# A change to a kernel

A Trainium2 kernel in Tile. Each change is traced through the code before it is run; then its result is given, and at the end why.

## The inputs

From the reference program:

~~~python
D_MODEL = 1024
BATCH = 1
SEQ = 256
DEPTH = 1
EPS = 1e-6
HEAD_DIM = 64
ROPE_THETA = 10000.0
NSA_HEADS = 8
NSA_KV_GROUPS = 2
NSA_GROUP = NSA_HEADS // NSA_KV_GROUPS
NSA_WIDTH = NSA_HEADS * HEAD_DIM
KV_WIDTH = NSA_KV_GROUPS * HEAD_DIM
CMP_BLOCK = 32
CMP_STRIDE = 16
CMP_HIDDEN = 128
SEL_BLOCK = 64
SEL_TOPK = 16
WINDOW = 512
Q_CHUNK = 32
FORCE_BONUS = 1000.0
HGRN_HEADS = 4
HGRN_EXPAND = 128
HGRN_HEAD_V = 128
HGRN_WIDTH = HGRN_HEADS * HGRN_EXPAND
HGRN_V_WIDTH = HGRN_HEADS * HGRN_HEAD_V
HGRN_CHUNK = 32
PEER_HEADS = 8
PEER_NKEYS = 128
PEER_NEXPERTS = PEER_NKEYS * PEER_NKEYS
PEER_QDIM = 256
PEER_TOPK = 16
PEER_TOK_CHUNK = 128
IN_SPLITS = (NSA_WIDTH, KV_WIDTH, KV_WIDTH, KV_WIDTH, KV_WIDTH, KV_WIDTH, KV_WIDTH, 3 * NSA_HEADS, HGRN_WIDTH, HGRN_WIDTH, HGRN_V_WIDTH, HGRN_V_WIDTH, 2 * D_MODEL)
IN_COLS = NSA_WIDTH + 6 * KV_WIDTH + 3 * NSA_HEADS + 2 * HGRN_WIDTH + 2 * HGRN_V_WIDTH + 2 * D_MODEL
kernel_name = 'nsa_hgrn2_peer_hybrid_block'
~~~

The reference program's inputs, by name, type and shape:

~~~text
x: float32 [1, 256, 1024]
c: float32 [1, 1024]
w_ada: float32 [1, 1024, 6144]
b_ada: float32 [1, 6144]
g_mix: float32 [1, 1024]
g_ffn: float32 [1, 1024]
w_in: float32 [1, 1024, 5400]
cmp_pos_k: float32 [1, 32, 64]
cmp_pos_v: float32 [1, 32, 64]
w_ck1: float32 [1, 2048, 128]
w_ck2: float32 [1, 128, 64]
w_cv1: float32 [1, 2048, 128]
w_cv2: float32 [1, 128, 64]
hgrn_lb_logits: float32 [2, 512]
hgrn_out_norm: float32 [1, 128]
w_branch: float32 [1, 2, 512, 1024]
w_out: float32 [1, 1024, 1024]
w_peer_q: float32 [1, 1024, 2048]
peer_sub_keys: float32 [1, 2, 8, 128, 128]
peer_u: float32 [1, 16384, 1024]
peer_v: float32 [1, 16384, 1024]
g_final: float32 [1024]
~~~

## The kernel

This version passes the check below. Parts that the changes do not touch are left out, as marked.

~~~python
from contextlib import ExitStack, nullcontext
from itertools import chain
import numpy as np
import concourse.bass as bass
import concourse.tile as tile
from concourse import mybir
from concourse._compat import with_exitstack
from concourse.masks import make_identity
F32 = mybir.dt.float32
F32R = mybir.dt.float32r
BF = mybir.dt.bfloat16
F16 = mybir.dt.float16
U32 = mybir.dt.uint32
AF = mybir.ActivationFunctionType
OP = mybir.AluOpType
AX = mybir.AxisListType
P = 128
D = 1024
T = 256
ND = D // P
NT = T // P
# ... lines 22 to 27 stand in the diff
NG = 2
# ... lines 29 to 37 stand in the diff
_o = 0
for _n, _w in (("c", 8), ("b", 48), ("gm", 8), ("gf", 8), ("ng", 1), ("lb", 8), ("pk", 16), ("pv", 16),
               ("ck2", 64), ("cv2", 64)):
    _SMALL[_n] = (_o, _w)
    _o += _w
NSMALL = _o
_CONST = {}
_o = 0
for _n, _w in (("cos", 128), ("sin", 128)):
# ... lines 47 to 50 left out
def ap_of(t, offset, dims):
    return bass.AP(tensor=t.tensor, offset=t.offset + offset, ap=[list(t.ap[0])] + dims)
@with_exitstack
def hybrid_block(ctx: ExitStack, tc: tile.TileContext, A):
    nc = tc.nc
    base = ctx.enter_context(tc.tile_pool(name="base", bufs=1))
    stream = ctx.enter_context(tc.tile_pool(name="stream", bufs=4))
    psum = ctx.enter_context(tc.tile_pool(name="psum", bufs=2, space=bass.MemoryType.PSUM))
    pre = ExitStack()
    pp = pre.enter_context(tc.tile_pool(name="pre", bufs=1))
    def ahead_of(name):
        return tc.high_priority(AHEAD[name]) if name in AHEAD else nullcontext()
    def load(src):
        r = stream.tile([P, WMAX], F32, name="raw", bufs=4)
        r = r[:, :src.shape[-1]]
        nc.sync.dma_start(r, src)
        return r
    def split_into(hi, lo, src, hook=None):
        nc.scalar.copy(hi, src)
        trail = lambda: nc.vector.tensor_tensor(lo, src, hi.bitcast(F32), op=OP.subtract)
        (hook or (lambda t: t()))(trail)
    def split_raw(r, into=None, hook=None):
        n = r.shape[-1]
        if into is not None:
            split_into(into[0], into[1], r, hook)
            return into
        hi = stream.tile([P, WMAX], F32R, name="hi", tag="hl", bufs=HL)[:, :n]
        lo = stream.tile([P, WMAX], F32R, name="lo", tag="hl", bufs=HL)[:, :n]
        split_into(hi, lo, r, hook)
        return hi, lo
    def split(src):
        with ahead_of("split"):
            return split_raw(load(src))
    def mm(out, l, r, start, stop):
        nc.tensor.matmul(out, l, r, start=start, stop=stop, skip_group_check=True)
    def mm3(out, lh, ll, rh, rl, start, stop):
        mm(out, lh, rh, start, False)
        mm(out, lh, rl, False, False)
        mm(out, ll, rh, False, stop)
    def pa(name):
        return psum.tile([P, 512], F32, name=name, tag="a", bufs=2)
    def ps(name):
        return psum.tile([P, 512], F32, name=name, tag="s", bufs=2)
    def py(name):
        return psum.tile([P, 512], F32, name=name, tag="y", bufs=4)
    small = base.tile([P, NSMALL], F32, name="small")
    nc.sync.dma_start(small, A["small"])
    S = {n: small[:, o:o + w] for n, (o, w) in _SMALL.items()}
    xT = base.tile([P, ND, T], F32, name="xT")
    for b in range(2):
        nc.sync.dma_start(xT[:, 4 * b:4 * b + 4], A["x"][:, 4 * b:4 * b + 4])
    const = pp.tile([P, NCONST], F32, name="const")
    C = {n: const[:, o:o + w] for n, (o, w) in _CONST.items()}
    ident = base.tile([P, P], F32, name="ident")
    make_identity(nc, ident)
    ones = base.tile([P, P], F32, name="ones")
    nc.vector.memset(ones, 1.0)
    warm = base.tile([P, 1], F32, name="warm")
    epsc = base.tile([P, 1], F32, name="epsc")
    nc.vector.memset(epsc, EPS)
    reset = pp.tile([P, T], F32, name="reset")
# ... lines 112 to 128 stand in the diff
            ada_sum(k, j)
            yield
        nc.vector.tensor_tensor(mod[:, k], mod[:, k], S["b"][:, k * ND:(k + 1) * ND], op=OP.add)
        if k == 4:
            nc.vector.scalar_tensor_tensor(modA[:, 1], mod[:, k], 1.0, S["gf"], op0=OP.add, op1=OP.mult)
    def advance(it, n=1):
        for _ in range(n):
            next(it, None)
    def rsqrt_start(r, ms, sums, scale):
        nc.vector.tensor_scalar(ms, sums, scale, EPS, op0=OP.mult, op1=OP.add)
        nc.scalar.activation(r, sums, AF.Abs_reciprocal_sqrt, bias=epsc, scale=scale)
    def rsqrt_step(r, ms, t):
        nc.vector.tensor_tensor(t, r, r, op=OP.mult)
        nc.vector.scalar_tensor_tensor(t, t, -0.5, ms, op0=OP.mult, op1=OP.mult)
        nc.vector.scalar_tensor_tensor(r, t, 1.5, r, op0=OP.add, op1=OP.mult)
    def rsqrt_to(r, ms, t, sums, scale):
        rsqrt_start(r, ms, sums, scale)
        rsqrt_step(r, ms, t)
    def rsqrt(pool, sums, n, scale, name, tag, bufs):
        ms, r, t = (pool.tile([P, n], F32, name=name + k, tag=tag, bufs=bufs) for k in "mrt")
        rsqrt_to(r, ms, t, sums, scale)
        return r
    def preload(func, after=None):
        nc.scalar.activation(warm, ones[:, 0:1] if after is None else after, func)
    ms_ = tc.manual_schedule()
    ms_.__enter__()
    pss = ps("ssq")
    nc.scalar.activation(cs, S["c"], AF.Sigmoid)
    nc.vector.tensor_tensor(cs, cs, S["c"], op=OP.mult)
    pcr = [py("pcr").rearrange("p (j q) -> p j q", j=4) for b in range(2)]
    for dt in range(ND):
        mm(pcr[dt // 4][:, dt % 4], cs[:, dt:dt + 1].to_broadcast([P, P]), ident, True, True)
    lbt = S["lb"].rearrange("p (r h) -> p r h", r=2)
    lb = base.tile([P, 6, 4], F32, name="lbw")
    nc.vector.tensor_tensor(lb[:, 2], lbt[:, 0], lbt[:, 1], op=OP.max)
    nc.vector.tensor_tensor(lb[:, 3], lbt[:, 0], lb[:, 2], op=OP.subtract)
    nc.vector.tensor_tensor(lb[:, 4], lbt[:, 1], lb[:, 2], op=OP.subtract)
    nc.scalar.activation(lb[:, 3:5], lb[:, 3:5], AF.Exp)
    preload(AF.Abs_reciprocal_sqrt)
    for b in range(2):
        nc.scalar.copy(crow[:, 512 * b:512 * b + 512], pcr[b].rearrange("p j q -> p (j q)"))
    xr = pp.tile([P, ND, T], F32, name="xr", tag="y8", bufs=2)
    for b in range(2):
        x4 = xT[:, 4 * b:4 * b + 4]
        nc.vector.tensor_tensor(xr[:, 4 * b:4 * b + 4], x4, x4, op=OP.mult)
        nc.vector.tensor_tensor(xr[:, 4 * b:4 * b + 2], xr[:, 4 * b:4 * b + 2], xr[:, 4 * b + 2:4 * b + 4], op=OP.add)
        for dt in range(4 * b, 4 * b + 2):
            mm(pss[:, :T], ones, xr[:, dt], dt == 0, dt == 5)
    hh = base.tile([P, ND, T], F32R, name="hh", tag="H", bufs=2)
    hl = base.tile([P, ND, T], F32R, name="hlo", tag="H", bufs=2)
    bg = base.tile([P, ND], F32, name="bg")
    nc.vector.scalar_tensor_tensor(bg, S["b"][:, ND:2 * ND], 1.0, S["gm"], op0=OP.add, op1=OP.mult)
    room = [pp.tile([P, 8, 512], F32, name="wf", tag="mg"), pp.tile([P, 4, 512], F32, name="wf2", tag="y8", bufs=2)]
    room += [pp.tile([P, 2, 512], F32, name="wf3", tag="p4", bufs=3) for i in range(3)]
    room = [t[:, i] for t in room for i in range(t.shape[1])]
    of = [(pa if i < 2 else py)("col").rearrange("p (a c) -> p a c", a=2) for i in range(2 * NG)]
    def f_some(j):
        for i in range(4 * NG):
            w = room[NG * j + i // 4][:, i % 4 * P:i % 4 * P + P]
            mm(of[i // 2][:, i % 2], w, xr[:, j], j == 0 and i % 2 == 0, j == ND - 1)
    def remainder(j):
        nc.vector.tensor_tensor(hl[:, j], xr[:, j], hh[:, j].bitcast(F32), op=OP.subtract)
    for j in range(ND):
        col = slice(j, j + 1)
        ada_sum(1, j)
# ... lines 194 to 231 left out
    ada = chain(ada_col(2), ada_col(4), ada_col(3))
    def tform(w, out, rh=None, rl=None):
        wh, wl = w
        rh, rl = (hh, hl) if rh is None else (rh, rl)
        for dt in range(ND):
            c = slice(dt * P, (dt + 1) * P)
            mm(out, wh[:, c], rh[:, dt], dt == 0, False)
            mm(out, wh[:, c], rl[:, dt], False, False)
        for dt in range(ND):
            c = slice(dt * P, (dt + 1) * P)
            mm(out, wl[:, c], rh[:, dt], False, dt == ND - 1)
    def rowform(src, n=256):
# ... lines 244 to 250 left out
        for hf in range(-(-ND // m)):
            rows = range(m * hf, min(m * hf + m, ND))
            wh, wl = split(src[hf][:, :len(rows) * n])
# ... lines 254 to 310 left out
    def queries(i):
# ... lines 312 to 315 left out
        pt = ps("pqT").rearrange("p (j a t) -> p j a t", j=2, a=NT)
# ... lines 317 to 322 left out
    R = {}
    def k_transpose(rot, name):
        kT[name] = pp.tile([P, 2, T], F32, name="kT" + name)
        nc.gpsimd.memset(kT[name], 0.0)
        pt = ps("pk").rearrange("p (a t) -> p a t", a=4)
        for tt in range(NT):
# ... lines 329 to 332 left out
    def cmp_rows(dup, pos, name):
        pt = ps("pc").rearrange("p (g t) -> p g t", g=2)
# ... lines 335 to 337 left out
        r = pp.tile([P, 16, 2, 15], F32, name="R" + name, tag="t2k", bufs=T2K)
# ... lines 339 to 348 left out
        R[name] = (rh, rl)
# ... lines 350 to 355 left out
        for tt in range(NT):
# ... lines 357 to 374 left out
        for tt in range(NT):
# ... lines 376 to 386 left out
    def compress(name):
        ph = ps("ph")
        rh, rl = R[name]
        for hf in range(2):
# ... lines 391 to 403 left out
        pt = ps("pht")
# ... lines 405 to 437 left out
    def softmax_gate(pS, nh, nk, prob, g24, clamp):
        st = pp.tile([P, 4, 8], F32, name="st", bufs=4)
# ... lines 440 to 444 left out
        for h in range(nh):
            nc.scalar.activation(prob[:, h], pS[:, h], AF.Exp, bias=st[:, 1, h:h + 1], scale=0.125,
                                 accum_out=st[:, 2, h:h + 1])
# ... lines 448 to 455 left out
    def attend(tt, bi, br, g):
# ... lines 457 to 459 left out
        if tt not in pos_:
            pos_[tt] = py("po").rearrange("p (j t) -> p j t", j=4)
        po = pos_[tt]
# ... lines 463 to 473 left out
        for kb in range(tt + 1):
            pt = ps("pT").rearrange("p (h t) -> p h t", h=4)
# ... lines 476 to 481 left out
    def attend_cmp(tt):
        assert done.count(tt) == 4
        qs = slice(tt * P, (tt + 1) * P)
        po = pos_[tt]
# ... lines 486 to 492 left out
        pt = ps("pTc").rearrange("p (g t) -> p g t", g=4)
# ... lines 494 to 510 left out
        nc.scalar.activation(f, f, AF.Identity, scale=-1.0, bias=ones[:, 0:1])
# ... lines 512 to 514 left out
        nc.scalar.activation(ki, bcum, AF.Exp, scale=-1.0)
# ... lines 516 to 524 left out
    def within():
        ke, ki = rec["ke"], rec["ki"]
        rec["ker"] = ker = pp.tile([P, NT, 4, P], F32, name="ker", tag="ker")
        for tt in range(NT):
            s = slice(tt * P, (tt + 1) * P)
            pt = ps("pke").rearrange("p (h t) -> p h t", h=4)
# ... lines 531 to 552 left out
    def recur(c):
        tt, cc = c // 4, c % 4
        if cc == 0:
            rec["po"] = py("poh").rearrange("p (h t) -> p h t", h=4)
        po, eb, ker, v = rec["po"], rec["eb"], rec["ker"], hv[0]
        if cc == 0:
            for h in range(4):
                mm(po[:, h], v[:, tt, h * P:(h + 1) * P], AT[tt][:, h], h == 0, False)
        rs = slice(32 * cc, 32 * cc + 32)
        if c > 0:
            for h in range(4):
                mm(po[:, h, rs], state[0][:, h], qd[h // 2][:, h % 2, c * 32:(c + 1) * 32], False, cc == 3 and h == 3)
        if c < 7:
            pkv = py("pkv").rearrange("p (h t) -> p h t", h=4)
# ... lines 567 to 570 left out
            if c == 0:
                nc.scalar.copy(new, pkv)
            else:
                for h in range(4):
                    nc.vector.scalar_tensor_tensor(new[:, h], state[0][:, h], eb[:, h, c * 32 + 31:c * 32 + 32],
                                                   pkv[:, h], op0=OP.mult, op1=OP.add)
            state[0] = new
        if cc == 3:
            oraw[tt] = pp.tile([P, 4, P], F32, name="oraw", tag="t2b", bufs=5)
            nc.scalar.copy(oraw[tt], po)
    def recur_norm(tt):
        s = slice(tt * P, (tt + 1) * P)
        on = oraw[tt]
        sq = pp.tile([P, 512], F32, name="sqh", tag="t2k", bufs=T2K)
        nc.scalar.activation(sq, on.rearrange("p h t -> p (h t)"), AF.Square)
        pq = ps("pq")
        mm(pq, ones, sq, True, True)
# ... lines 588 to 591 left out
        split_into(ohh[:, :, s], ohl[:, :, s], on)
    count = {}
    for ch in ORDER:
        i = count.get(ch, 0)
# ... lines 596 to 603 left out
        elif ch == "a":
            advance(ada)
        elif ch == "M":
# ... lines 607 to 609 left out
        elif ch.isdigit():
# ... lines 611 to 615 left out
                    attend(j // 5, *((2, "w", 0), (2, "w", 1), (1, "s", 0), (1, "s", 1))[j % 5])
        else:
            with ahead_of(ch):
                {"f": forget, "p": lambda: rec_query(i), "g": lambda: rec_gate(i), "q": lambda: queries(0),
                 "Q": lambda: queries(1), "K": keys_cs, "W": keys_w, "V": values_cs, "h": lambda: rec_value(0),
                 "H": lambda: rec_value(1), "x": lambda: compress("k"), "X": lambda: compress("v"),
                 "c": compressed_k, "C": compressed_v, "d": decays, "e": within, "r": lambda: recur(i)}[ch]()
    assert n_merge == 8 and count["r"] == 8 and count["p"] == count["g"] == 2
    preload(AF.Abs_reciprocal_sqrt, mg[:, 15, 0:1])
# ... lines 625 to 650 stand in the diff
        return ready[used[0] - 1]
    with ahead_of("br"):
        prefetch()
        prefetch()
    ctx.enter_context(tc.manual_schedule())
    yh = pp.tile([P, ND, T], F32R, name="yh", tag="y8", bufs=2)
    yl = pp.tile([P, ND, T], F32R, name="yl", tag="y8", bufs=2)
    for cp in range(4):
        pb = []
        for br, (zh, zl) in enumerate(((oah, oal), (ohh, ohl))):
            wh, wl = take()
            o = pa("pbr").rearrange("p (a t) -> p a t", a=2)
            for a in range(2):
                for kt in range(4):
                    c = slice(kt * 256 + a * P, kt * 256 + a * P + P)
                    mm3(o[:, a], wh[:, c], wl[:, c], zh[:, kt], zl[:, kt], kt == 0, kt == 3)
            yb = pp.tile([P, 2, T], F32, name="yb%d" % br, tag="t2k", bufs=T2K)
            pb.append(yb)
            def evac(trail):
                nc.vector.tensor_tensor(yb, o, mg[:, 8 * br + 2 * cp:8 * br + 2 * cp + 2], op=OP.mult)
                if br == 1:
                    nc.vector.tensor_tensor(pb[0], pb[0], pb[1], op=OP.add)
                    nc.scalar.copy(yh[:, 2 * cp:2 * cp + 2], pb[0])
                trail()
            prefetch(evac)
            if 2 * cp + br in ADA_BR:
                advance(ada)
        nc.vector.tensor_tensor(yl[:, 2 * cp:2 * cp + 2], pb[0], yh[:, 2 * cp:2 * cp + 2].bitcast(F32), op=OP.subtract)
    pss = ps("ssq2")
    hx = base.tile([P, ND, T + 2], F32R, name="hx", tag="H", bufs=2)
    hy = base.tile([P, ND, T + 2], F32R, name="hy", tag="H", bufs=2)
    def pair(name, n, zh, zl, before_last=None):
        o = [py(name)[:, :n] for j in range(2)]
        w = [take(), take()]
        for dt in range(ND):
            c = slice(dt * P, (dt + 1) * P)
            for j in range(2):
                mm(o[j], w[j][0][:, c], zh[:, dt], dt == 0, False)
            mm(o[0], w[0][1][:, c], zh[:, dt], False, False)
            for j in range(2):
                mm(o[j], w[j][0][:, c], zl[:, dt], False, j == 0 and dt == ND - 1)
        for dt in range(ND):
            mm(o[1], w[1][1][:, dt * P:(dt + 1) * P], zh[:, dt], False, dt == ND - 1)
        return o
    prefetch()
    sqa = None
    for j in range(ND):
        if j == 0:
            o2 = pair("pout", T, yh, yl)
        if j > 1:
            o = pa("pout")[:, :T]
            tform(take(), o, yh, yl)
# ... lines 703 to 705 left out
        def evac(trail):
            nc.vector.scalar_tensor_tensor(xT[:, j], o, mod[:, 2, j:j + 1], xT[:, j], op0=OP.mult, op1=OP.add)
            nc.scalar.activation(hx[:, j, :T], xT[:, j], AF.Identity, scale=A1)
            trail()
            nc.vector.scalar_tensor_tensor(hy[:, j, :T], xT[:, j], A1, hx[:, j, :T].bitcast(F32), op0=OP.mult,
                                           op1=OP.subtract)
        prefetch(evac)
        sq = pp.tile([P, T], F32, name="sq", tag="t2k", bufs=T2K)
        nc.scalar.activation(sq, xT[:, j], AF.Square)
        if j == 0:
            sqa = sq
        else:
            sqn = pp.tile([P, T], F32, name="sqa", tag="t2k", bufs=T2K)
            nc.vector.tensor_tensor(sqn, sqa, sq, op=OP.add)
            sqa = sqn
        if j == 3:
            advance(ada, 99)
            shc = base.tile([P, ND, 2], F32, name="shc")
            nc.vector.memset(shc, 0.0)
            nc.vector.tensor_copy(shc[:, :, 0], mod[:, 3])
            nc.scalar.copy(hx[:, :, T:], shc)
            nc.vector.tensor_tensor(hy[:, :, T:], shc, hx[:, :, T:].bitcast(F32), op=OP.subtract)
    prefetch()
    o2 = pair("pq16", T + 2, hx, hy)
    mm(pss[:, :T], ones, sqa, True, True)
    prefetch()
    r2t = [base.tile([P, T], F32, name="r2%d" % i) for i in range(1)]
    r2 = r2t[0]
    t2 = [pp.tile([P, T], F32, name="r2" + k, tag="r1k", bufs=3) for k in "mt"]
# ... lines 735 to 751 stand in the diff
    i1T = pe.tile([P, T], F16, name="i1T")
    i2T = pe.tile([P, T], F16, name="i2T")
    gth = pe.tile([P, T], F16, name="gth")
    gtl = pe.tile([P, T], F16, name="gtl")
    iota = pe.tile([P, P, 4], F16, name="iota")
# ... lines 757 to 768 stand in the diff
        for b in range(4):
            o = py("psc").rearrange("p (h k) -> p h k", h=4)
            for h in range(4):
                hp = 4 * b + h
# ... lines 773 to 778 stand in the diff
        for v, m, i in rows:
            nc.vector.max_index(i[:, 0:8], m[:, 0:8], v)
        for v, m, i in rows:
            nc.vector.match_replace(v, m[:, 0:8], v, -3.0e38)
        yield 1.2
        for v, m, i in rows:
            nc.vector.max(m[:, 8:16], v)
        for v, m, i in rows:
            nc.vector.max_index(i[:, 8:16], m[:, 8:16], v)
        yield 0.8
    def topk(tt, sco):
        s = slice(tt * P, (tt + 1) * P)
        vals = sc(256).rearrange("p (h p2 k) -> p h p2 k", h=8, p2=2)
        idx = sc(256).bitcast(U32).rearrange("p (h p2 k) -> p h p2 k", h=8, p2=2)
        for h in range(8):
            yield from top16([(sco[:, 2 * h + i], vals[:, h, i], idx[:, h, i]) for i in range(2)])
        nc.vector.tensor_tensor(comb[:, :, :64].rearrange("p h (i j) -> p h i j", i=4),
                                vals[:, :, 0, 0:4, None].to_broadcast([P, 8, 4, 16]),
                                vals[:, :, 1, None, :].to_broadcast([P, 8, 4, 16]), op=OP.add)
        nc.vector.tensor_tensor(comb[:, :, 64:].rearrange("p h (i j) -> p h i j", i=12),
                                vals[:, :, 0, 4:16, None].to_broadcast([P, 8, 12, 4]),
                                vals[:, :, 1, None, 0:4].to_broadcast([P, 8, 12, 4]), op=OP.add)
        top = sc(128).rearrange("p (h k) -> p h k", h=8)
        pos = sc(128).bitcast(U32).rearrange("p (h k) -> p h k", h=8)
        for h in range(0, 8, 2):
            yield from top16([(comb[:, h + i], top[:, h + i], pos[:, h + i]) for i in range(2)])
# ... lines 805 to 810 left out
        nc.vector.scalar_tensor_tensor(fi, fi, -12.0, f4, op0=OP.add, op1=OP.max)
        nc.vector.tensor_scalar(f4, fi, 16.0, None, op0=OP.mult)
        nc.vector.tensor_scalar(ft, fi, 4.0, 48.0, op0=OP.mult, op1=OP.add)
        nc.vector.tensor_tensor(f4, f4, ft, op=OP.min)
        ij = sc(128).bitcast(F16).rearrange("p (a n) -> p a n", a=2)
        nc.vector.tensor_copy(ij[:, 0], fi)
        nc.vector.tensor_tensor(ij[:, 1], fp, f4, op=OP.subtract)
        yield 1.4
        ix16 = sc(128).bitcast(F16).rearrange("p (h p2 k) -> p h p2 k", h=8, p2=2)
        nc.vector.tensor_copy(ix16, idx)
        sel = sc(256).rearrange("p (a n) -> p a n", a=2)
        for a in range(2):
            nc.vector.tensor_tensor(oh, ij[:, a, :, None].to_broadcast([P, P, 16]),
                                    rank[:, None, :].to_broadcast([P, P, 16]), op=OP.is_equal)
            yield 2.2
            oh4 = oh.rearrange("p (h k) r -> p h k r", h=8)
            nc.vector.tensor_tensor(oh4, oh4, ix16[:, :, a, None, :].to_broadcast([P, 8, 16, 16]), op=OP.mult)
            yield 1.14
            nc.vector.tensor_reduce(sel[:, a], oh, axis=AX.X, op=OP.add)
            yield 2.2
        g = sc(128).rearrange("p (h k) -> p h k", h=8)
        gs = sc(8)
        nc.vector.tensor_tensor(g, top, top[:, :, 0:1].to_broadcast([P, 8, 16]), op=OP.subtract)
        nc.scalar.activation(g, g, AF.Exp)
        yield 0.2
        yield 1.4
        nc.vector.tensor_reduce(gs, g, axis=AX.X, op=OP.add)
        nc.vector.reciprocal(gs, gs)
# ... lines 839 to 844 stand in the diff
        nc.tensor.transpose(pt[:, 1], sel[:, 1], ident)
        nc.tensor.transpose(pt[:, 2], g.rearrange("p h k -> p (h k)"), ident)
        yield 0.0
        nc.scalar.copy(i1T[:, s], pt[:, 0])
        nc.scalar.copy(i2T[:, s], pt[:, 1])
        nc.scalar.copy(gth[:, s], pt[:, 2])
# ... lines 851 to 935 stand in the diff
        while budget[0] > 0:
            c = next(it, None)
# ... lines 938 to 958 stand in the diff
        nc.scalar.copy(bq[:, j:j + 1], o[:, T:T + 1])
        nc.scalar.activation(qp[:, j], qp[:, j], AF.Identity, bias=bq[:, j:j + 1])
    query(0, o2[0], lambda: None)
    before = o2[1]
    for j in range(2, 17):
        o = before
        if j < 16:
            before = py("pq16")[:, :T + 2]
            tform(take(), before, hx, hy)
            prefetch(lambda trail: query(j - 1, o, trail))
        else:
            query(j - 1, o, lambda: None)
        if j == 4:
            nc.sync.dma_start(keys, A["keys"])
        if 3 <= j < 7:
            k = 2 * (j - 3)
            nc.vector.tensor_tensor(h2[:, k:k + 2], xT[:, k:k + 2], r2[:, None, :].to_broadcast([P, 2, T]), op=OP.mult)
# ... lines 976 to 1037 stand in the diff
    ang = np.arange(T, dtype=np.float32)[:, None] * inv[None, :]
    cos = np.cos(ang).astype(np.float32)
    sin = np.sin(ang).astype(np.float32)
    cosf = np.concatenate([cos, cos], 1).reshape(NT, P, 64).transpose(1, 0, 2).reshape(P, 128)
    sinf = np.concatenate([-sin, sin], 1).reshape(NT, P, 64).transpose(1, 0, 2).reshape(P, 128)
    p = np.arange(P)
    mask = np.zeros((P, 256), np.float32)
    mask[:, 128:][p[None, :] > p[:, None]] = NEG
    maskc = np.full((NT, P, 32), NEG, np.float32)
    for tt in range(NT):
# ... lines 1048 to 1050 left out
    maskc = maskc.transpose(1, 0, 2).reshape(P, 64)
    blk = ((p[:, None] // 32 == p[None, :] // 32) & (p[:, None] <= p[None, :])).astype(np.float32)
    return np.concatenate([cosf, sinf], 1).astype(np.float32), np.concatenate([mask, maskc, blk], 1).astype(np.float32)
def _layout(inp):
    a = {k: np.asarray(v) for k, v in inp.items()}
    out = {}
    out["x"] = a["x"][0].T.reshape(ND, P, T).transpose(1, 0, 2)
    col = lambda v: v.reshape(-1, P).T
    pos = lambda v: v.reshape(16, 2, 64).transpose(1, 2, 0).reshape(P, 16)
    w = a["w_in"][0]
    heads = list(HEADS)
    q = w[:, 0:512].reshape(D, 8, 64)[:, heads].reshape(D, 512)
    kc, vc, ks, vs, kw, vw = (w[:, 512 + 128 * i:640 + 128 * i] for i in range(6))
    gl = w[:, 1280:1304].reshape(D, 8, 3).transpose(0, 2, 1).reshape(D, 24)
    hq, hf, hi, hg = (w[:, 1304 + 512 * i:1816 + 512 * i] for i in range(4))
    mg = w[:, 3352:5400]
    out["small"] = np.concatenate([
        col(a["c"][0]), col(a["b_ada"][0]), col(a["g_mix"][0]), col(a["g_ffn"][0]), col(a["hgrn_out_norm"][0]),
# ... lines 1069 to 1076 stand in the diff
    out["w_vg"] = np.concatenate([vg, np.zeros((P, 280), vg.dtype)], 1).reshape(P, 3, 840).transpose(1, 0, 2)
    tcol = lambda m: m.reshape(ND, P, -1, P).transpose(2, 1, 0, 3).reshape(-1, P, 1024)
    out["w_col"] = tcol(np.concatenate([hf, hq, hg, mg], 1))
    out["w_first"] = np.concatenate([hf, hq, hg], 1).reshape(ND, P, 3, 512).transpose(2, 0, 1, 3)
    for n in ("k", "v"):
        out["w_c" + n] = (a["w_c%s1" % n][0].reshape(2, 8, 2, 64, P).transpose(0, 2, 3, 1, 4).reshape(2, P, 1024))
    wb = a["w_branch"][0]
    b0 = wb[0].reshape(8, 64, D)[heads].reshape(512, D)
    out["w_br"] = np.stack([b0, wb[1]]).reshape(2, 4, P, 4, 256).transpose(0, 3, 2, 1, 4).reshape(2, 4, P, 1024)
    out["w_out"] = tcol(a["w_out"][0])
# ... lines 1087 to 1095 stand in the diff
    from concourse.bass_utils import run_bass_kernel_spmd as _run
    nc = _bacc.Bacc("TRN2", target_bir_lowering=False, num_devices=1)
    arrays, args = {}, {}
    for name, a in _layout(inputs).items():
        arrays[f"in_{name}_dram"] = a
        args[name] = nc.dram_tensor(f"in_{name}_dram", a.shape, mybir.dt.from_np(a.dtype), kind="ExternalInput").ap()
    args["out"] = nc.dram_tensor("out_0_dram", (T, D), F32, kind="ExternalOutput").ap()
    with tile.TileContext(nc) as tc:
        hybrid_block(tc, args)
    r = _run(nc, [arrays], core_ids=[0])
    return r.results[0]["out_0_dram"].reshape(1, T, D)
~~~

## The check

Each version is built for the chip and then run in the instruction-level simulator with its race detector on. The run must end, and the outputs must be finite and agree with the reference within bounds. A version can fail by a data race, a semaphore race, a deadlock, NaN or inf, wrong values, a read of memory that it has not written, or a refusal by the build. The simulator fills memory that was never written with NaN and refuses most reads of bytes that still belong to an earlier tile. Tile gives a tile its slot at its first write; tiles of one tag take their slots in the order in which the code first writes them, while other ready work may be reordered; a deadlock over slots is found when the kernel is built. The race detector takes semaphore waits and drains, with what follows from them, as order. Queue order serves between TensorE's matmuls and transposes, except in the row-tile case below; on another engine it does not order a compute instruction's write after an earlier compute instruction's read, whatever the distance. It also counts as data races, when nothing orders them, two engines on one PSUM bank and 32-partition quadrant, reads included; two matmuls from different row tiles of one tiling mode into one bank and quadrant; and two Pool instructions in which different Q7 cores both read or both write the same 16 partitions, the cores being counted from each operand's start partition. A wait on an engine's compute instruction covers its earlier compute instructions. Most reads of SBUF or PSUM bytes last written under another tensor's name are refused, padding included.

## Change 1, to the kernel above

~~~diff
--- before.py
+++ after.py
@@ -22,6 +22,9 @@
 EPS = 1e-6
 NEG = -1e30
 GS = 2.0 ** 14
+DT = 192
+NS = T - DT
+NJ = P * NS // P
 WMAX = 1024
 T2K = 6
 HL = 6
@@ -29,9 +32,7 @@
 ORDER = "hafpHgpaadgeaWQaaarVrKaqarrararXrxaCacr2301NM45a8M76aM9aaMMaaMaMaaaMa"
 AHEAD = dict(C=400, K=60, W=10, X=30, br=60, c=200, d=10, f=100, p=10, rn=30, split=30, x=10)
 ADA_BR = [0,1,2,3]
-KA = 34
-BU = 1.4
-BV = 1.2
+BU = 2.3
 TC = 8
 HEADS = (0, 4, 1, 5, 2, 6, 3, 7)
 _SMALL = {}
@@ -112,17 +113,12 @@
     nc.vector.memset(reset, 1.0)
     nc.vector.memset(ap_of(reset, 0, [[32, 8], [1, 1]]), 0.0)
     cs = base.tile([P, ND], F32, name="cs")
-    crow = pp.tile([P, D], F32, name="crow")
+    crow = base.tile([P, D], F32, name="crow")
     mod = base.tile([P, 6, ND], F32, name="mod")
     modA = base.tile([P, 2, ND], F32, name="modA")
-    def ada_step(acc, dt, first):
-        r = load(A["ada"][dt])
-        if first:
-            nc.vector.tensor_scalar(acc, r, cs[:, dt:dt + 1], None, op0=OP.mult)
-        else:
-            nc.vector.scalar_tensor_tensor(acc, r, cs[:, dt:dt + 1], acc, op0=OP.mult, op1=OP.add)
-    def ada_sum(k, j):
-        r = load(A["ada_t"][k, j])
+    def ada_sum(k, j, r=None):
+        if r is None:
+            r = load(A["ada_t"][k, j])
         nc.vector.scalar_tensor_tensor(r, r, 1.0, crow, op0=OP.mult, op1=OP.mult, accum_out=mod[:, k, j:j + 1])
     def ada_col(k):
         for j in range(ND):
@@ -625,26 +621,31 @@
     srcs = [A["w_br"][br, cp] for cp in range(4) for br in range(2)] + [A["w_out"][j] for j in range(ND)]
     srcs += [A["w_pq"][j] for j in range(16)]
     n_pre = len(srcs)
-    srcs += [A["u"][k] for k in range(P)] + [A["v"][k] for k in range(P)]
-    ready, last, ahead = [], [], []
+    ready, ahead = [], []
+    tabs = [A["u"][k] for k in range(P)] + [A["v_row"][k * P:(k + 1) * P] for k in range(P)]
+    held = []
     used = [0]
+    def table_ahead():
+        i = len(held)
+        if i >= len(tabs):
+            return
+        tag = "raw" if i % 5 in (0, 3) or i < 3 else "hl"
+        r = stream.tile([P, WMAX], F32, name="tab", tag=tag, bufs=4 if tag == "raw" else HL)
+        nc.sync.dma_start(r, tabs[i])
+        held.append(r)
     def load_ahead():
         i = len(ready) + len(ahead)
         if i < len(srcs):
             ahead.append(load(srcs[i]))
+        elif len(held) < 3:
+            table_ahead()
     def prefetch(hook=None):
         i = len(ready)
         if i >= len(srcs):
             return
         while len(ahead) < 1:
             load_ahead()
-        into = None
-        k = i - (len(srcs) - 4)
-        if k >= 0:
-            if k == 0:
-                last.append(pe.tile([P, 8, D], F32R, name="last", tag="ga"))
-            into = [last[0][:, 2 * k + a] for a in range(2)]
-        ready.append(split_raw(ahead.pop(0), into, hook))
+        ready.append(split_raw(ahead.pop(0), None, hook))
         load_ahead()
     def take():
         used[0] += 1
@@ -735,17 +736,14 @@
     rsqrt_to(r2, t2[0], t2[1], pss[:, :T], 1.0 / D)
     pre.close()
     pe = ctx.enter_context(tc.tile_pool(name="peer", bufs=1, reuse_waits="tile"))
-    GB = pe.tile([P, (P - KA) * T], F32, name="gb")
-    ga = pe.tile([P, KA, T], F32, name="ga", tag="ga")
-    gb = GB.rearrange("p (k t) -> p k t", t=T)
-    scr = GB[:, (64 - KA) * T:]
-    def G(k, n):
-        assert k >= KA or k + n <= KA
-        return gb[:, k - KA:k - KA + n] if k >= KA else ga[:, k:k + n]
-    off = [0]
-    def sc(n, shape=None, dt=F32):
-        a = scr[:, off[0]:off[0] + n]
+    GB = pe.tile([P, P * DT], F32, name="gb")
+    W = GB.rearrange("p (k t) -> p k t", t=DT)
+    h2 = pe.tile([P, ND, T], F32, name="h2")
+    off = [P * DT - 15900]
+    def sc(n, dt=F32):
+        a = GB[:, off[0]:off[0] + n]
         off[0] += n
+        assert off[0] <= P * DT
         return a
     keys = sc(2048)
     qp = sc(16 * T).rearrange("p (h t) -> p h t", h=16)
@@ -757,12 +755,16 @@
     nc.gpsimd.iota(iota, pattern=[[1, P], [0, 4]], base=0, channel_multiplier=0, allow_small_or_imprecise_dtypes=True)
     rank = sc(64).bitcast(F16)[:, :16]
     nc.gpsimd.iota(rank, pattern=[[1, 16]], base=0, channel_multiplier=0, allow_small_or_imprecise_dtypes=True)
-    h2 = GB[:, :ND * T].rearrange("p (a t) -> p a t", a=ND)
     bq = sc(16)
     u4, u2 = sc(128).bitcast(U32), sc(128).bitcast(U32)
     comb = sc(896).rearrange("p (h k) -> p h k", h=8)
     fp, f4, fi, ft = sc(128), sc(128), sc(128), sc(128)
     oh = sc(1024).bitcast(F16).rearrange("p (n r) -> p n r", r=16)
+    own = pe.tile([P, 2, P], F32, name="own")
+    pairs = pe.tile([P, 2, NJ], F32, name="pairs")
+    act = pe.tile([P, 2, NJ], F32, name="act")
+    hrow = pe.tile([P, D], F32, name="hrow")
+    two = pe.tile([P, NS], F32, name="two")
     def scores(tt):
         s = slice(tt * P, (tt + 1) * P)
         sco = sc(2048).rearrange("p (h k) -> p h k", h=16)
@@ -773,6 +775,7 @@
                 mm(o[:, h], qp[:, hp, s], keys[:, hp * P:(hp + 1) * P], h == 0, True)
             nc.scalar.copy(sco[:, 4 * b:4 * b + 4], o)
         return sco
+    n_first = [0]
     def top16(rows):
         for v, m, i in rows:
             nc.vector.max(m[:, 0:8], v)
@@ -839,6 +842,12 @@
         nc.vector.tensor_scalar(gs, gs, GS, None, op0=OP.mult)
         nc.vector.tensor_tensor(g, g, gs[:, :, None].to_broadcast([P, 8, 16]), op=OP.mult)
         yield 0.6
+        if tt == NT - 1:
+            nc.vector.scalar_tensor_tensor(own[:, 0].bitcast(U32), sel[:, 1], float(P), sel[:, 0], op0=OP.mult,
+                                           op1=OP.add)
+            nc.vector.tensor_copy(own[:, 1], g.rearrange("p h k -> p (h k)"))
+            spread()
+            n_first[0] = 1
         yield 1.4
         pt = ps("pidx").rearrange("p (a t) -> p a t", a=4)
         nc.tensor.transpose(pt[:, 0], sel[:, 0], ident)
@@ -851,85 +860,107 @@
         yield 1.4
         nc.vector.tensor_tensor(gtl[:, s], pt[:, 2], gth[:, s], op=OP.subtract)
         yield 0.3
-    def g_phase(hf):
-        n = T // TC
+    def spread():
+        nc.vector.tensor_copy(pairs[NS:], own[NS:, :, NJ:])
+        nc.gpsimd.dma_start(pairs[:NS], own[NS:, :, :NJ])
+    gat = []
+    def room():
+        if not gat:
+            for i in range(2):
+                g = base.tile([P, 2, D], F32, name="gat", tag="H", bufs=2)
+                gat.extend((g[:, 0], g[:, 1]))
+        gat.append(gat.pop(0))
+        return gat[-1]
+    def fetch(table, j):
+        r = room()
+        nc.gpsimd.indirect_dma_start(out=r, out_offset=None, in_=A[table],
+                                     in_offset=bass.IndirectOffsetOnAxis(ap=pairs[:, 0, j:j + 1].bitcast(U32), axis=0))
+        return r
+    def ada_last(j):
+        r = room()
+        nc.gpsimd.dma_start(r, A["ada_t"][5, j])
+        return r
+    AHEAD_G = 3
+    def sparse():
+        todo = [("u_row", j) for j in range(NJ)] + [(None, j) for j in range(ND)] + [("v_row", j) for j in range(NJ)]
+        came = []
+        def get():
+            if todo:
+                what, j = todo.pop(0)
+                came.append((what, j, ada_last(j) if what is None else fetch(what, j)))
+        for i in range(AHEAD_G):
+            get()
+        while came:
+            what, j, r = came.pop(0)
+            if what == "u_row":
+                nc.vector.scalar_tensor_tensor(r, r, 1.0, hrow, op0=OP.mult, op1=OP.mult,
+                                               accum_out=act[:, 0, j:j + 1])
+                if j == NJ - 1:
+                    nc.scalar.activation(act[:, 0], act[:, 0], AF.Gelu_apprx_tanh)
+            elif what is None:
+                ada_sum(5, j, r)
+                if j == 0:
+                    nc.vector.scalar_tensor_tensor(act[:, 1], act[:, 0], 1.0 / GS, pairs[:, 1], op0=OP.mult,
+                                                   op1=OP.mult)
+                if j == ND - 1:
+                    nc.vector.tensor_tensor(mod[:, 5], mod[:, 5], S["b"][:, 5 * ND:], op=OP.add)
+            elif j == 0:
+                nc.vector.tensor_scalar(acc[0], r, act[:, 1, j:j + 1], None, op0=OP.mult)
+            else:
+                nc.vector.scalar_tensor_tensor(acc[0], r, act[:, 1, j:j + 1], acc[0], op0=OP.mult, op1=OP.add)
+            get()
+            yield 1.25
+    acc = [pe.tile([P, D], F32, name="acc")]
+    n_gated, n_keys = [0], [0]
+    def g_phase():
+        n = DT // TC
         ab, po = {}, {}
         def tok(x, c, m):
             x = x[:, c * TC:(c + 1) * TC].rearrange("p (b t) -> p b t", t=4)
             return x[:, :, None, :].to_broadcast([P, TC // 4, m, 4])
+        io = iota[:, None].to_broadcast([P, TC // 4, P, 4])
         for c in range(n + 2):
             if c < n:
-                oe = pe.tile([P, TC // 4, 64, 4], F16, name="oe", bufs=1)
-                nc.vector.tensor_tensor(oe, iota[:, None, 64 * hf:64 * hf + 64].to_broadcast([P, TC // 4, 64, 4]),
-                                        tok(i2T, c, 64), op=OP.is_equal)
+                oe = pe.tile([P, TC // 4, P, 4], F16, name="oe", bufs=1)
+                nc.vector.tensor_tensor(oe, io, tok(i2T, c, P), op=OP.is_equal)
                 oa = pe.tile([P, TC // 4, P, 4], F16, name="oa", bufs=2)
-                nc.vector.tensor_tensor(oa, iota[:, None].to_broadcast([P, TC // 4, P, 4]), tok(i1T, c, P),
-                                        op=OP.is_equal)
-                ob = pe.tile([P, 2, TC // 4, 64, 4], F16, name="ob", bufs=2)
-                nc.vector.tensor_tensor(ob[:, 0], oe, tok(gth, c, 64), op=OP.mult)
-                nc.vector.tensor_tensor(ob[:, 1], oe, tok(gtl, c, 64), op=OP.mult)
+                nc.vector.tensor_tensor(oa, io, tok(i1T, c, P), op=OP.is_equal)
+                yield 1.4
+                ob = pe.tile([P, 2, TC // 4, P, 4], F16, name="ob", bufs=2)
+                nc.vector.tensor_tensor(ob[:, 0], oe, tok(gth, c, P), op=OP.mult)
+                nc.vector.tensor_tensor(ob[:, 1], oe, tok(gtl, c, P), op=OP.mult)
                 ab[c] = (oa, ob)
-            yield 1.6
+            yield 1.4
             if 0 < c <= n:
                 oa, ob = ab.pop(c - 1)
-                po[c - 1] = ps("pG").rearrange("p (t k) -> p t k", k=64)
-                for t in range(TC):
-                    for a in range(2):
-                        mm(po[c - 1][:, t], oa[:, t // 4, :, t % 4], ob[:, a, t // 4, :, t % 4], a == 0, a == 1)
+                po[c - 1] = []
+                for b in range(TC // 4):
+                    o = ps("pG").rearrange("p (t k) -> p t k", k=P)
+                    po[c - 1].append(o)
+                    for t in range(4):
+                        for a in range(2):
+                            mm(o[:, t], oa[:, b, :, t], ob[:, a, b, :, t], a == 0, a == 1)
             if c > 1:
-                g = po.pop(c - 2).rearrange("p t k -> p k t")
-                for k, m in ((0, KA), (KA, 64 - KA)) if hf == 0 else ((0, 64),):
-                    w = G(64 * hf + k, m)[:, :, (c - 2) * TC:(c - 1) * TC]
-                    nc.vector.scalar_tensor_tensor(w, g[:, k:k + m], 1.0 / GS, w, op0=OP.mult, op1=OP.mult)
-                yield 0.62
-    tail = GB
-    x2 = tail[:, 0:2048].rearrange("p (a c) -> p a c", a=NT)
-    gf = tail[:, 2048:3072]
-    gfin = tail[:, 3072:4096]
-    bf = tail[:, 4096:5120]
-    out_sb = tail[:, 5120:7168].rearrange("p (a c) -> p a c", a=NT)
-    acc = tail[:, 7168:8192]
-    st = pe.tile([P, 32], F32, name="st")
-    def late():
-        nc.sync.dma_start(gfin, bass.AP(tensor=A["g_final"].tensor, offset=A["g_final"].offset, ap=[[0, P], [1, D]]))
-        nc.sync.dma_start(bf, bass.AP(tensor=A["b_gf"].tensor, offset=A["b_gf"].offset, ap=[[0, P], [1, D]]))
-        preload(AF.Abs_reciprocal_sqrt)
-        for dt in range(ND):
-            ada_step(acc, dt, dt == 0)
-            yield 2.4
-        yield 1.2
-        for c in range(2):
-            cs_ = slice(c * 512, (c + 1) * 512)
-            o = ps("pgf")
-            mm(o, ones, acc[:, cs_], True, True)
-            yield 1.2
-            nc.vector.tensor_tensor(gf[:, cs_], o, bf[:, cs_], op=OP.add)
-        for n in range(NT):
-            for b in range(2):
-                o = ps("px2").rearrange("p (a c) -> p a c", a=4)
-                for j in range(4):
-                    nc.tensor.transpose(o[:, j], xT[:, 4 * b + j, n * P:(n + 1) * P], ident)
-                nc.scalar.copy(x2[:, n, 512 * b:512 * b + 512], o.rearrange("p a c -> p (a c)"))
-                yield 1.2
-    def gated(n, c):
-        p = slice(c * 512, (c + 1) * 512)
-        y = Y[2 * n + c]
-        nc.vector.tensor_tensor(out_sb[:, n, p], y, gf[:, p], op=OP.mult)
-        nc.vector.tensor_tensor(x2[:, n, p], x2[:, n, p], out_sb[:, n, p], op=OP.add)
-        nc.scalar.activation(y, x2[:, n, p], AF.Square, accum_out=st[:, 2 * n + c:2 * n + c + 1])
-        if n * c == 0:
-            nc.vector.tensor_tensor(out_sb[:, n, p], x2[:, n, p], gfin[:, p], op=OP.mult)
-    def finish(n):
-        ss, ms, r, t = (st[:, 4 + 4 * n + i:5 + 4 * n + i] for i in range(4))
-        nc.vector.tensor_tensor(ss, st[:, 2 * n:2 * n + 1], st[:, 2 * n + 1:2 * n + 2], op=OP.add)
-        rsqrt_to(r, ms, t, ss, 1.0 / D)
-        for c in range(2):
-            p = slice(c * 512, (c + 1) * 512)
-            if n * c == 0:
-                nc.scalar.activation(out_sb[:, n, p], out_sb[:, n, p], AF.Copy, scale=r)
-            else:
-                nc.vector.scalar_tensor_tensor(out_sb[:, n, p], x2[:, n, p], r, gfin[:, p], op0=OP.mult, op1=OP.mult)
-            nc.sync.dma_start(A["out"][n * P:(n + 1) * P, p], out_sb[:, n, p])
+                kd = n_keys[0]
+                for b, o in enumerate(po.pop(c - 2)):
+                    g = o.rearrange("p t k -> p k t")
+                    t0 = (c - 2) * TC + 4 * b
+                    if kd:
+                        w = W[:, :kd, t0:t0 + 4]
+                        nc.vector.scalar_tensor_tensor(w, g[:, :kd], 1.0 / GS, w, op0=OP.mult, op1=OP.mult)
+                    if kd < P:
+                        nc.scalar.activation(W[:, kd:, t0:t0 + 4], g[:, kd:], AF.Copy, scale=1.0 / GS)
+                n_gated[0] = (c - 1) * TC
+                yield 1.0
+    def gelu(k, o):
+        nd = n_gated[0]
+        if nd:
+            g = pe.tile([P, 2, DT], F32, name="gl", bufs=2)
+            nc.scalar.activation(g[:, :, :nd], o[:, :, :nd], AF.Gelu_apprx_tanh)
+            nc.vector.tensor_tensor(W[:, k:k + 2, :nd], g[:, :, :nd], W[:, k:k + 2, :nd], op=OP.mult)
+        if nd < DT:
+            nc.scalar.activation(W[:, k:k + 2, nd:], o[:, :, nd:], AF.Gelu_apprx_tanh)
+        n_keys[0] = k + 2
     budget = [0.0]
     def spend(it, more):
         budget[0] = min(budget[0] + more, 4.0)
@@ -938,21 +969,6 @@
             if c is None:
                 return
             budget[0] -= c
-    W = {}
-    def w_split(k, n):
-        if k == 0:
-            wh = stream.tile([P, WMAX], F32R, name="w0", tag="hl", bufs=HL)
-            wh = wh.rearrange("p (a k t) -> p a k t", a=2, t=T)
-        else:
-            wh = base.tile([P, ND, T], F32R, name="wh", tag="H", bufs=2).rearrange("p (a k) t -> p a k t", a=2)
-        split_into(wh[:, 0, :n], wh[:, 1, :n], G(k, n))
-        for i in range(n):
-            W[k + i] = (wh[:, 0, i], wh[:, 1, i])
-    def part(n, c, k, a, first, last):
-        s = slice(n * P, (n + 1) * P)
-        cs_ = slice(c * 512, (c + 1) * 512)
-        vh, vl = ready[n_pre + P + k]
-        mm(Y[2 * n + c], W[k][1 if a == 1 else 0][:, s], (vl if a == 2 else vh)[:, cs_], first, last)
     def query(j, o, trail):
         nc.vector.tensor_tensor(qp[:, j], o[:, :T], r2, op=OP.mult)
         trail()
@@ -976,62 +992,95 @@
         if 5 <= j < 13:
             k = j - 5
             nc.scalar.activation(h2[:, k], h2[:, k], AF.Identity, scale=modA[:, 1, k:k + 1], bias=mod[:, 3, k:k + 1])
-    hh = base.tile([P, ND, T], F32R, name="hh", tag="H", bufs=2)
-    hl = base.tile([P, ND, T], F32R, name="hlo", tag="H", bufs=2)
-    for j in range(ND):
-        nc.vector.tensor_copy(hh[:, j], h2[:, j])
-        nc.vector.tensor_tensor(hl[:, j], h2[:, j], hh[:, j].bitcast(F32), op=OP.subtract)
+    while len(held) < 10:
+        table_ahead()
     sco = [scores(0), scores(1)]
-    work = None
+    h2d = pe.tile([P, ND, 2, NS], F32, name="h2d", tag="oa", bufs=2)
+    nc.vector.tensor_tensor(two, ident[:, :NS], ident[:, NS:], op=OP.add)
+    nc.scalar.copy(h2d, h2[:, :, None, DT:].to_broadcast([P, ND, 2, NS]))
+    work = chain(topk(1, sco[1]), topk(0, sco[0]), g_phase())
+    rows = sparse()
     for k in range(P):
         if k % 2 == 0:
-            o = pa("pu").rearrange("p (a t) -> p a t", a=2)
-        tform(take(), o[:, k % 2])
-        prefetch()
+            o = pa("pu")[:, :2 * DT].rearrange("p (a t) -> p a t", a=2)
+        r = held[k]
+        for dt in range(ND):
+            mm(o[:, k % 2], r[:, dt * P:(dt + 1) * P], h2[:, dt, :DT], dt == 0, dt == ND - 1)
+        table_ahead()
+        if k == 0:
+            for b in range(2):
+                pt = ps("phr").rearrange("p (a c) -> p a c", a=4)
+                for j in range(4):
+                    nc.tensor.transpose(pt[:, j], h2d[:, 4 * b + j].rearrange("p a t -> p (a t)"), ident)
+                nc.scalar.copy(hrow[:, 512 * b:512 * b + 512], pt.rearrange("p a c -> p (a c)"))
         if k % 2:
-            nc.scalar.activation(G(k - 1, 2), o, AF.Gelu_apprx_tanh)
-        if k == 0:
-            work = chain(topk(0, sco[0]), topk(1, sco[1]))
-        if k == 64:
-            advance(work, 9999)
-            work = g_phase(0)
-            budget[0] = 0.0
-        if k == P - 3:
-            advance(work, 9999)
-            w_split(0, 2)
-            work = g_phase(1)
-            advance(work, 1)
-        elif k < P - 3:
-            spend(work, BU)
-    Y = [py("Y%d" % i) for i in range(4)]
-    budget[0] = 0.0
-    w_split(2, 4)
+            gelu(k - 1, o)
+        if n_first[0]:
+            if n_gated[0] in (0, DT) or k % 2:
+                advance(rows)
+        spend(work, BU - (1.25 if n_first[0] and (n_gated[0] in (0, DT) or k % 2) else 0.0))
+    advance(work, 9999)
+    Y = [py("Y%d" % i).rearrange("p (a t) -> p a t", a=2) for i in range(4)]
+    def part(j, k, first, last):
+        mm(Y[j // 2][:, j % 2, :DT], held[P + k][:, j * P:(j + 1) * P], W[:, k], first, last)
+    tail = GB
+    x2 = tail[:, 0:2048].rearrange("p (a t) -> p a t", a=ND)
+    gfin = tail[:, 2048:3072]
+    out_sb = tail[:, 3072:5120].rearrange("p (a c) -> p a c", a=NT)
+    junk = tail[:, 5120:5632]
+    st = pe.tile([P, 32], F32, name="st")
     for k in range(P - 4):
-        for a in range(2):
-            for n in range(NT):
-                for c in range(2):
-                    part(n, c, k, a, k == 0 and a == 0, False)
+        for j in range(ND):
+            part(j, k, k == 0 and j % 2 == 0, False)
+        table_ahead()
+        if k < 110 and k % 8 != 7:
+            advance(rows, 2 if k < 30 and k % 2 else 1)
+        elif k >= 110:
+            advance(rows, 9)
+        if k == 40:
+            nc.sync.dma_start(gfin, bass.AP(tensor=A["g_final"].tensor, offset=A["g_final"].offset,
+                                            ap=[[0, P], [1, D]]))
+            preload(AF.Abs_reciprocal_sqrt)
+    advance(rows, 9999)
+    for j in range(ND):
+        mm(Y[j // 2][:, j % 2, DT:], acc[0][:, j * P:(j + 1) * P], two, False, False)
+    R = {}
+    def rows_of(j):
         for n in range(NT):
-            for c in range(2):
-                part(n, c, k, 2, False, False)
-        prefetch()
-        if k >= P - 6:
-            prefetch()
-        if k % 4 == 3:
-            if k == 59:
-                advance(work, 9999)
-                work = late()
-                budget[0] = 0.0
-            w_split(k + 3, min(4, P - k - 3))
-        spend(work, BV)
-    for i in range(2 * NT):
-        n, c = i // 2, i % 2
+            b = j // 4
+            if j % 4 == 0:
+                R[n, b] = (pa if n == 0 else ps)("pr").rearrange("p (a c) -> p a c", a=4)
+            nc.tensor.transpose(R[n, b][:, j % 4], x2[:, j, n * P:(n + 1) * P], ident)
+    def squares(n, b, a, m, i):
+        nc.scalar.activation(junk[:, :m * P].rearrange("p (a c) -> p a c", c=P), R[n, b][:, a:a + m], AF.Square,
+                             accum_out=st[:, 4 * n + i:4 * n + i + 1])
+    for j in range(ND):
         for k in range(P - 4, P):
-            for a in range(3):
-                part(n, c, k, a, False, k == P - 1 and a == 2)
-        gated(n, c)
-        if c:
-            finish(n)
+            part(j, k, False, k == P - 1)
+        if j:
+            rows_of(j - 1)
+        nc.vector.scalar_tensor_tensor(x2[:, j], Y[j // 2][:, j % 2], mod[:, 5, j:j + 1], xT[:, j], op0=OP.mult,
+                                       op1=OP.add)
+        for n in range(NT):
+            if j == 4:
+                squares(n, 0, 0, 4, 0)
+                nc.vector.tensor_tensor(out_sb[:, n, :512], R[n, 0].rearrange("p a c -> p (a c)"), gfin[:, :512],
+                                        op=OP.mult)
+            elif j > 5:
+                squares(n, 1, (0, 2)[j - 6], (2, 1)[j - 6], j - 5)
+    rows_of(ND - 1)
+    for n in range(NT):
+        squares(n, 1, 3, 1, 3)
+    for n in range(NT):
+        ss, ms, r, t = (st[:, 8 + 4 * n + i:9 + 4 * n + i] for i in range(4))
+        nc.vector.tensor_reduce(ss, st[:, 4 * n:4 * n + 4], axis=AX.X, op=OP.add)
+        rsqrt_to(r, ms, t, ss, 1.0 / D)
+        nc.scalar.activation(out_sb[:, n, :512], out_sb[:, n, :512], AF.Copy, scale=r)
+        nc.vector.scalar_tensor_tensor(out_sb[:, n, 512:], R[n, 1].rearrange("p a c -> p (a c)"), r, gfin[:, 512:],
+                                       op0=OP.mult, op1=OP.mult)
+        for c in range(2):
+            p = slice(c * 512, (c + 1) * 512)
+            nc.sync.dma_start(A["out"][n * P:(n + 1) * P, p], out_sb[:, n, p])
 def _constants():
     half = 32
     inv = (np.float32(10000.0) ** (-np.arange(half, dtype=np.float32) / np.float32(half))).astype(np.float32)
@@ -1069,8 +1118,7 @@
         a["hgrn_lb_logits"].reshape(2, 4, P).transpose(2, 0, 1).reshape(P, 8), pos(a["cmp_pos_k"][0]),
         pos(a["cmp_pos_v"][0]), a["w_ck2"][0], a["w_cv2"][0]], 1)
     out["const"], out["masks"] = _constants()
-    out["ada"] = a["w_ada"][0][:, 5 * D:].reshape(ND, P, D)
-    out["ada_t"] = a["w_ada"][0][:, :5 * D].T.reshape(5, ND, P, D)
+    out["ada_t"] = a["w_ada"][0].T.reshape(6, ND, P, D)
     rows = np.concatenate([q, kc, ks, kw, vw, hi], 1)
     out["w_row"] = rows.reshape(2, 4, P, 6, 256).transpose(3, 0, 2, 1, 4).reshape(6, 2, P, 1024)
     vg = np.concatenate([vc, vs, gl], 1).reshape(ND, P, 280).transpose(1, 0, 2).reshape(P, ND * 280)
@@ -1087,9 +1135,9 @@
     out["w_pq"] = tcol(a["w_peer_q"][0])
     out["keys"] = a["peer_sub_keys"][0].transpose(3, 1, 0, 2).reshape(P, 2048)
     out["u"] = a["peer_u"][0].reshape(P, P, ND, P).transpose(1, 3, 2, 0).reshape(P, P, 1024)
-    out["v"] = a["peer_v"][0].reshape(P, P, 1024).transpose(1, 0, 2)
+    out["u_row"] = a["peer_u"][0].reshape(P, P, 1024).transpose(1, 0, 2).reshape(P * P, 1024)
+    out["v_row"] = a["peer_v"][0].reshape(P, P, 1024).transpose(1, 0, 2).reshape(P * P, 1024)
     out["g_final"] = a["g_final"]
-    out["b_gf"] = a["b_ada"][0, 5 * D:]
     return {k: np.ascontiguousarray(v) for k, v in out.items()}
 def kernel(**inputs):
     import concourse.bacc as _bacc
~~~

### Trace

**1. Hunks in order.**
- Constants: DT=192, NS=64, NJ=64; KA and BV go, BU=2.3.
- `crow` moves from pool `pre` to `base`; `ada_step` goes; `ada_sum` can take a row tile.
- `srcs` loses 256 u/v entries. `held`/`table_ahead` load raw tables into tags "raw" (4) and "hl" (6). `prefetch` loses `last`.
- Pool `peer`: `GB` [P,24576], new `h2`, scratch from column 8676; `ga` goes.
- New `own`, `pairs`, `act`, `hrow`, `two`, `acc`, `gl`, `h2d` (tag "oa"). `gat` takes tag "H".
- `topk(1)` writes `own` and calls `spread`; `sparse` issues indirect DMAs.
- `g_phase` covers 192 tokens and all 128 keys; `gelu` is new.
- The u and v loops use single fp32 matmuls; new tail with transposes into tags "a" and "s".
- Layout: `ada_t` has 6 parts; `u_row`, `v_row` added.

**2. Scratch.** Start is 24576-15900 = 8676. keys 2048, qp 4096, rank 64, bq 16, u4/u2 256, comb 896, fp..ft 512, oh 1024, two `sco` 4096, two topk at 256+256+128+128+128+128+256+128+8 = 1416 each: 15840 in the printed lines. That is under 15900, and `assert off[0] <= P * DT` guards the rest.

**3. Does `gelu` overwrite live scratch?** Live scratch starts at `rank`, column 14820, key 77. One topk costs about 24+1.4+11.1+5.3 = 42 in the printed yields. `topk(1)` at 2.3 per k ends near k=18; then 1.05 per k remains, so `topk(0)` ends near k=59. `gelu(76)` is later by some 17 trips. The omitted lines 805-810 would need a further 18 or so of cost to matter. `g_phase` starts only after both topk in the chain, so its writes to `W[:, kd:]` hit dead scratch.

**4. Gate bookkeeping.** At `c > 1`, `kd = n_keys[0]` is read, both halves are handled and `n_gated` is set with no yield between. Keys below kd are multiplied; keys from kd on receive the gate. `gelu` multiplies columns `:nd` and writes the rest. Each element gets one gelu and one gate. `g_phase` needs about 24·3.8 = 91 units, and `advance(work, 9999)` finishes it anyway.

**5. Index maths.** `own[:, 0]` = i2·128+i1. `u_row` and `v_row` are transposed (1,0,2), so that is their row number. Partitions 64-127 of `own` are tokens 192-255; `pairs[NS:]` holds columns 64-127 and `pairs[:NS]` columns 0-63. `h2d` repeats the 64 tokens twice, so `hrow` matches both halves, and `two` adds them back. These agree.

**6. PSUM flags in Y.** `part` starts only at k==0 and even j, clearing the whole bank. Odd j then overwrites on clear bits, and so does the `DT:` write from `acc`. TensorE order holds this. In the u loop the second start in a bank follows a finished group. Closed.

**7. Table slots.** Of the first ten tables 0,1,2,3,5,8 are "raw" against 4 slots, so the DMA of table 5 waits for a release. Table i waits only for a lower table, whose readers need no later one. No cycle is seen.

**8. Does every hook still run?** `srcs` now has 8+8+16 = 32 entries. `prefetch` begins `if i >= len(srcs): return`, ahead of any use of `hook`. Count of `ready`: 2 at "br", 8 in the branch loop = 10, 1 = 11, 8 in the w_out loop = 19, 1 = 20, 1 after `pair("pq16")` = 21. In the query loop j=2 makes 22 and j=12 makes 32. At j=13, 14, 15 the call returns at once, so `lambda trail: query(j - 1, o, trail)` never runs. Queries 12, 13 and 14 are lost.

**9. Consequence.** `qp[:, j]` is written only in `query`. `scores` reads `qp[:, hp, s]` for hp = 4·b+h, 12 to 15 at b=3. Rows 12-14 lie in `GB` at columns 10724+3072 to 10724+3840, which no earlier line writes (`keys` ends at 10724). That memory was freed by `pre.close()` or never written. Before the change `srcs` had 288 entries, so the return was not reached here. If the build succeeds, this read is refused in every schedule.

**10. Space, in bytes per partition: peer.** GB 98304, h2 8192, i1T/i2T/gth/gtl 2048, iota 1024, own 1024, pairs 512, act 512, hrow 4096, two 256, acc 4096. oe [2,128,4] F16 is 2048. Tag "oa" is sized by `h2d`, 8·2·64·4 = 4096, two slots 8192. ob is 4096·2 = 8192, gl 1536·2 = 3072, st 128. Sum: 141696.

**11. Space: base and stream.** small 241·4 = 964, xT 8192, ident and ones 1024, warm and epsc 8, cs 32, crow 4096, mod 192, modA 64, lb 96, bg 32, H 2·8256 = 16512, shc 64, r2 1024. Sum 32300, before padding. Stream is (4+6)·4096 = 40960. Total 141696+32300+40960 = 214956.

**12. Against the limit.** The Trainium skill's SBUF page gives 224 KiB active less 16 KiB of descriptor scratch, about 208 KiB = 212992. The total is over by 1964 without padding. As a check, the earlier kernel: peer 96256+34816+2048+1024+1024+4096+4096+128 = 143488, base 28204, stream 40960, sum 212652. That is 340 below the limit, so the method fits a kernel that builds. The change is -1792 in peer and +4096 for `crow`, net +2304 against 340. Omitted base tiles could only add to it. These pools are open together: `base`, `stream` and `peer` all live to the end.

**13. Other new accesses.** `ada_sum(5, j, r)` reads `crow`, now in `base`, so it survives `pre.close()`. `room` is rebound only after `f_some` has used the old list. The four `gat` halves rotate with three ahead, and the reuse is a tracked dependence.

**14. Weighing.** Two faults remain. The space overrun is met when the kernel is built and does not depend on a schedule; its one weak point is that the usable size is stated as approximate. Should it fit, the skipped queries make `scores` read unwritten `qp` rows, a refused read. The build comes first, so the forecast is a refusal for lack of SBUF space, with the unwritten read as the alternative.

Verdict before the run: the build refuses it (chance of passing: 3 in 100).

### Result

The version was refused by the build.

~~~text
ValueError: Not enough space for pool "peer" with 138.375 kb per partition, max_allocated=0 in MemoryType.SB. There was 136.21875 kb per partition left
  Pool allocated at kernel.py:738
  line 1152, in kernel: hybrid_block(tc, args)
~~~

## Trying a fix

Steps 10 to 12 found this: pool "peer" needs 138.375 kb against 136.21875, 2.15625 over. Repair must free that; `h2d` doubles both "oa" slots, whereas tag "ob" already has 4 KiB slots. The skipped hooks of steps 8 and 9 are mended too.

~~~diff
--- before.py
+++ after.py
@@ -643,4 +643,7 @@
         i = len(ready)
         if i >= len(srcs):
+            if hook is not None:
+                hook(lambda: None)
+            load_ahead()
             return
         while len(ahead) < 1:
@@ -996,5 +999,5 @@
         table_ahead()
     sco = [scores(0), scores(1)]
-    h2d = pe.tile([P, ND, 2, NS], F32, name="h2d", tag="oa", bufs=2)
+    h2d = pe.tile([P, ND, 2, NS], F32, name="h2d", tag="ob", bufs=2)
     nc.vector.tensor_tensor(two, ident[:, :NS], ident[:, NS:], op=OP.add)
     nc.scalar.copy(h2d, h2[:, :, None, DT:].to_broadcast([P, ND, 2, NS]))
~~~

The two "oa" slots shrink from 4096 to 2048 bytes each, so "peer" needs 134.375 kb and 1.84375 remain. `h2d` is last read at k == 0, before any `ob` is written. Queries 12 to 14 now run, so every `qp` row is written before `scores`. The risk is a hidden fault: slot order, since first writes of "pG" and of table 5 precede the last reads of their slots' old tiles in the code, or a race in the unrun indirect loads. Chance of passing: 72 in 100.

The patched version passed the check.

The run confirms that the pool fits and that the whole patched version passes; it was not run on a chip. The patch cures both faults and gives up no part of the change: `h2d` and `ob` share slots at different times. No run took the hook lines alone, so their need rests on the count in step 8. The added `load_ahead()` only starts two table loads earlier and is not proven necessary.

## Why change 1 failed

The rule is one of space: a pool must fit in what the pools still open leave per partition, and a tag costs its largest tile times its bufs. Before the change `crow` went away with `pre.close()`, and the old kernel had 96 bytes to spare, if the left-out base tiles are unchanged.

The second rule concerns work handed over as a hook: a call that has nothing left to fetch must still run it. Before the change the u and v entries in `srcs` kept the early return out of reach of the calls that carry a hook.

On a chip. The build refuses this version, so no program exists and nothing reaches a chip.

The trace in hindsight. The forecast was right. Steps 10 to 12 decided it: the pool sum of step 10 is exact. In step 12 the sum of 212652 is added up rightly, but its 340 is too high as the spare space of the old kernel: the message's remainder gives 139488 + 4096 - 143488 = 96, because, if the limit is the 212992 of step 12, left-out tiles or padding take 244 bytes more than the sum in step 11. Its conclusion stands, and the doubt about the approximate limit is settled. Step 7 is too narrow in "Table i waits only for a lower table": the first tables of tags "raw" and "hl" take slots that weight tiles held, so they wait for the readers of those tiles. Those readers need no table, so that step's finding of no cycle is unchanged. The lost queries of step 8 were never reached by a run of the failing version. They recount correctly: the 32 sources are used up at j = 12. The patched version does not have this fault, as `hook(lambda: None)` now stands before the return.

To carry over. When a change moves a tile out of a pool that closes early and reshapes the pool opened after it, add both pools in bytes, since a smaller late pool can still fail to fit. Size each tag by its largest tile. When a source list is shortened, count whether the calls that carry hooks still reach them.
